# A change to a kernel

A Trainium2 kernel in raw Bass. Each change is traced through the code before it is run; then its result is given, and at the end why.

## The inputs

From the reference program:

~~~python
D_MODEL = 1024
BATCH = 1
SEQ = 1024
DEPTH = 1
DEC_BATCH = 8
DEC_SEQ = 1
PAST_LEN = 2048
PAGE_SIZE = 128
HEAD_DIM = 64
DIL_GROUPS = ((128, 1), (512, 4), (2048, 16))
N_GROUPS = 3
HEADS_PER_GROUP = 4
N_DIL_HEADS = N_GROUPS * HEADS_PER_GROUP
DIL_WIDTH = N_DIL_HEADS * HEAD_DIM
DIL_OUT = HEADS_PER_GROUP * HEAD_DIM
BLOCK = 128
POOL_WINDOWS = (2, 4, 8, 16)
POOL_GROUP = 128
POOL_WIDTH = POOL_GROUP * len(POOL_WINDOWS)
POOL_STATE = max(POOL_WINDOWS) - 1
MEM_LEN = 256
MEM_HEADS = 4
MEM_HEAD_DIM = 128
MEM_WIDTH = MEM_HEADS * MEM_HEAD_DIM
N_BUCKETS = 32
MAX_DISTANCE = 2048
D_FF = 2816
N_BRANCH = 3
IN_COLS = 3 * DIL_WIDTH + POOL_WIDTH + MEM_WIDTH + N_BRANCH * D_MODEL
EPS = 1e-6
NEG_INF = -1e30
kernel_name = "hybrid_dilated_pool_memory_decoder_step"
_drawn_inputs = setup_inputs
def setup_inputs(seed: int = 0) -> dict:
    key = jax.random.key(seed)
    ks = iter(jax.random.split(key, 40))
    f32 = jnp.float32
    def nrm(shape, scale):
        return jax.random.normal(next(ks), shape, f32) * scale
    def gain(shape):
        return 1.0 + nrm(shape, 0.1)
    D = D_MODEL
    inp = {}
    inp["x_prompt"] = nrm((BATCH, SEQ, D), 1.0)
    inp["x_sample"] = nrm((DEC_BATCH, DEC_SEQ, D), 1.0)
    for g, (win, dil) in enumerate(DIL_GROUPS):
        inp["cache_win%d_kv" % g] = nrm((DEPTH, DEC_BATCH, min(win, PAST_LEN), 2, HEADS_PER_GROUP, HEAD_DIM), 1.0)
    inp["state_pool"] = nrm((DEPTH, DEC_BATCH, POOL_STATE, POOL_WIDTH), 1.0)
    inp["cache_mem_kv"] = nrm((DEPTH, DEC_BATCH, MEM_LEN, 2, MEM_HEADS, MEM_HEAD_DIM), 1.0)
    inp["mem_prompt"] = nrm((BATCH, MEM_LEN, D), 1.0)
    inp["rel_bias"] = nrm((N_BUCKETS, N_DIL_HEADS), 0.5)
    inp["g_ffn1"] = gain((DEPTH, D))
    inp["w1_gate"] = nrm((DEPTH, D, D_FF), D ** -0.5)
    inp["w1_up"] = nrm((DEPTH, D, D_FF), D ** -0.5)
    inp["w1_down"] = nrm((DEPTH, D_FF, D), D_FF ** -0.5)
    inp["g_mix"] = gain((DEPTH, D))
    inp["w_in"] = nrm((DEPTH, D, IN_COLS), D ** -0.5)
    inp["w_pool"] = nrm((DEPTH, len(POOL_WINDOWS), POOL_GROUP, POOL_GROUP), POOL_GROUP ** -0.5)
    inp["pool_scale"] = gain((DEPTH, POOL_WIDTH))
    inp["g_mem"] = gain((DEPTH, D))
    inp["w_mem_kv"] = nrm((DEPTH, D, 2 * MEM_WIDTH), D ** -0.5)
    inp["w_oa"] = nrm((DEPTH, DIL_OUT, D), DIL_OUT ** -0.5)
    inp["w_ob"] = nrm((DEPTH, POOL_WIDTH, D), POOL_WIDTH ** -0.5)
    inp["w_oc"] = nrm((DEPTH, MEM_WIDTH, D), MEM_WIDTH ** -0.5)
    inp["w_out"] = nrm((DEPTH, D, D), D ** -0.5)
    inp["g_ffn2"] = gain((DEPTH, D))
    inp["w2_gate"] = nrm((DEPTH, D, D_FF), D ** -0.5)
    inp["w2_up"] = nrm((DEPTH, D, D_FF), D ** -0.5)
    inp["w2_down"] = nrm((DEPTH, D_FF, D), D_FF ** -0.5)
    inp["g_final"] = gain((D,))
    return inp
def setup_inputs(seed=0):
    import zlib
    import numpy as np
    out = dict(_drawn_inputs(seed))
    spreads = {}
    factors = {}
    for name, (base, spread) in spreads.items():
        noise = np.random.default_rng([zlib.crc32(name.encode()), seed]).standard_normal(out[name].shape)
        drawn = base * np.exp(spread * noise) if base else spread * noise
        out[name] = __import__('jax').numpy.asarray(drawn.astype(out[name].dtype))
    for name, factor in factors.items():
        out[name] = (out[name] * factor).astype(out[name].dtype)
    return out
~~~

## The kernel

This version passes the check below. Parts that the changes do not touch are left out, as marked.

~~~python
from contextlib import ExitStack
import math
import numpy as np
import concourse.bass as bass
from concourse import mybir
F32 = mybir.dt.float32
F32R = mybir.dt.float32r
ALU = mybir.AluOpType
ACT = mybir.ActivationFunctionType
AX_X = mybir.AxisListType.X
P = 128
D = 1024
SEQ = 1024
NS = 8
T = SEQ + NS
KD = D // P
CHUNKS = ((0, 352), (352, 352), (704, 328))
NCH = len(CHUNKS)
CH = CHUNKS[0][1]
TB = SEQ // P
F = 2816
EPS = 1e-6
G_FFN1, G_MIX, G_MEM, G_FFN2, G_FINAL = range(5)
# ... lines 24 to 26 left out
    def __init__(self, eng, sem, base=0):
        self.eng, self.sem, self.base, self.n = eng, sem, base, 0
# ... lines 29 to 37 left out
class Stage:
    def __init__(self, nc, name):
        self.nc, self.name, self.ctx = nc, name, ExitStack()
    def __enter__(self):
        return self
    def __exit__(self, *e):
        return self.ctx.__exit__(*e)
    def sbuf(self, name, shape, dt=F32):
        return self.ctx.enter_context(self.nc.sbuf_tensor(f"{self.name}_{name}", shape, dt))
    def sem(self, name):
        sem = self.nc.alloc_semaphore(f"{self.name}_{name}")
        SEMS.append(sem)
        return sem
    def block(self):
        return self.ctx.enter_context(self.nc.Block())
def chunk(c):
    return slice(CHUNKS[c][0], CHUNKS[c][0] + CHUNKS[c][1])
def width(c):
    return slice(0, CHUNKS[c][1])
class Stream:
    def __init__(self, nc, ctx):
        self.raw = ctx.enter_context(nc.sbuf_tensor("stream_raw", [P, KD, 2 * P], F32))
        self.high, self.low = ([ctx.enter_context(nc.sbuf_tensor(f"stream_{part}{t}", [P, KD, P], F32R))
                                for t in range(2)] for part in ("high", "low"))
        self.arrived = nc.alloc_semaphore("stream_arrived")
        self.rounded = nc.alloc_semaphore("stream_rounded")
        self.split = nc.alloc_semaphore("stream_split")
        self.base = 0
    def load(self, sp, n, w, col, i=None):
        if not isinstance(n, int) or n > 0:
            sp.wait_ge(self.split, 2 * n)
        first = col if i is None else col(i)
        sp.dma_start(self.raw[:, :, :], w[:, :, bass.ds(first, 2 * P)]).then_inc(self.arrived, 16)
# ... lines 71 to 83 left out
    def __init__(self, st, m, which):
        self.m, self.which = m, which
        self.high = st.sem("part_high")
        self.low = st.sem("part_low")
# ... lines 88 to 98 left out
        tok = st.sbuf("tok", [P, TB + 1, D])
        junk = st.sbuf("junk", [P, 2, D])
        stat = st.sbuf("stat", [P, 3, TB + 1])
# ... lines 102 to 105 left out
        rows = st.sbuf("table", [NG * HG, NG, 384])
# ... lines 107 to 111 left out
        turned = st.sem("turned")
        taken = st.sem("taken")
        ones_set = st.sem("ones_set")
        squared = st.sem("squared")
        shifted = st.sem("shifted")
        rooted = st.sem("rooted")
        inverted = st.sem("inverted")
# ... lines 119 to 122 left out
        m.bias_stored = st.sem("stored")
        block = st.block()
# ... lines 125 to 190 left out
            def root(s):
                b = order_b[s]
                act.wait_ge(shifted, s + 1)
                act.activation(stat[0:size(b), 1, b:b + 1], stat[0:size(b), 1, b:b + 1], ACT.Sqrt).then_inc(rooted, 1)
# ... lines 195 to 205 left out
            def shift(s):
                b = order_b[s]
                dve.wait_ge(squared, s + 1)
                dve.tensor_scalar(stat[0:size(b), 1, b:b + 1], stat[0:size(b), 0, b:b + 1], 1.0 / D, EPS, ALU.mult,
                                  ALU.add).then_inc(shifted, 1)
# ... lines 211 to 244 left out
    def __init__(self, parts, parts_from, norm=None, roots_from=NCH):
        self.parts, self.parts_from, self.norm, self.roots_from = parts, parts_from, norm, roots_from
# ... lines 247 to 249 left out
    def tensor(self, pe, c):
        if c >= self.parts_from:
            pe.wait_ge(self.parts.low, (c + 1) * KD)
        if self.norm and c == NCH - 1:
            pe.wait_ge(self.norm.rooted, NCH)
    def scalar(self, act):
        for c in range(self.parts_from, NCH):
            for k in range(KD):
                self.parts.scalar_high(act, k, c)
        for c in range(self.roots_from, NCH):
            self.norm.scalar_root(act, c)
    def vector(self, dve):
        for c in range(self.parts_from, NCH):
            for k in range(KD):
                self.parts.vector_low(dve, KD * c + k + 1, k, c)
# ... lines 265 to 270 left out
    def __init__(self, st, m, which, banks, sq=None, ssum=None):
# ... lines 272 to 275 left out
        self.squared = st.sem("squared")
        self.summed = st.sem("summed")
        self.meaned = st.sem("meaned")
        self.rooted = st.sem("rooted")
        self.inverted = st.sem("inverted")
# ... lines 281 to 285 left out
    def add(self, engine, count, parity, c):
        engine.wait_ge(self.squared, count + 1)
        engine.wait_ge(self.summed, count + 2)
        engine.tensor_tensor(self.ssum[:, chunk(c)], self.ssum[:, chunk(c)], self.sq[:, parity, width(c)],
                          ALU.add).then_inc(self.summed, 1)
# ... lines 291 to 303 left out
FT = F // P
PAIRS = FT // 2
SIDES = 2 * PAIRS
DOWN_RING = 3
# ... lines 308 to 311 left out
QW = HALF // 2
ORDER = (1, 2, 6, 5, 7, 3, 4)
BANK = {1: 0, 6: 0, 7: 0, 4: 0, 2: 1, 5: 2, 3: 3}
FRESH = (1, 2, 5, 3)
TAKES = 8
S_ORDER = {5: 0, 7: 1, 6: 2, 3: 3}
def product(pe, out, w_high, w_low, a_high, a_low, first, last):
    pe.matmul(out, w_high, a_high, start=first, stop=False)
    pe.matmul(out, w_low, a_high, start=False, stop=False)
    return pe.matmul(out, w_high, a_low, start=False, stop=last)
def columns(n, j):
    return slice(n * HALF + j * QW, n * HALF + (j + 1) * QW)
class Rights:
    def __init__(self, st, m, which):
        self.m, self.which = m, which
# ... lines 327 to 330 left out
        self.extra = self.space.enter_context(m.nc.sbuf_tensor(f"{st.name}_rights", shape, F32R))
# ... lines 332 to 362 left out
        at = self.which * KD + k_half * K2
# ... lines 364 to 367 left out
    def scalar_gained(self, act, p, k_half, n, j):
        for k in range(K2):
            act.activation(self.full(p, j)[:, k, :], self.x(k_half, n, j)[:, k, :], ACT.Copy,
                           scale=self.gain(k_half)[:, k:k + 1]).then_inc(self.gained_act, 1)
# ... lines 372 to 429 left out
    def gpsimd(self, gp, j):
        gp.wait_ge(self.combined, 3 * j + 1)
        gp.wait_ge(self.gained_act, 2 * K2 * (j + 1))
        self.difference(gp, 7, 3, 7, j, self.combined_gp)
class Lefts:
    def __init__(self, st, m, w_gate, w_up):
        self.m = m
        self.w = [w.rearrange("a (k p) f -> p (a k) f", p=P) for w in (w_gate, w_up)]
        self.sums = st.sbuf("sums", [P, 4, K2 * P])
# ... lines 439 to 444 left out
        self.rounded = st.sem("w_rounded")
        self.ready = st.sem("w_ready")
        self.base = m.raw_base
    def block(self, row, k_half):
        return self.m.stream.raw[:, k_half * K2:(k_half + 1) * K2, row * P:(row + 1) * P]
# ... lines 450 to 454 left out
    def load(self, sp, q):
        sp.wait_ge(self.ready, len(ORDER) * q)
        i, side = divmod(q, 2)
        sp.dma_start(self.m.stream.raw[:, :, :], self.w[side][:, :, i * 2 * P:(i + 1) * 2 * P]).then_inc(self.m.raw_in, 16)
# ... lines 459 to 479 left out
    def vector(self, dve, q, n):
        p = ORDER[n]
        dve.wait_ge(self.rounded, len(ORDER) * q + n + 1)
        dve.tensor_tensor(self.tiles[1][p - 1], self.source(p), self.tiles[0][p - 1].bitcast(F32), ALU.subtract
                          ).then_inc(self.ready, 1)
class Down:
    def __init__(self, st, m, w_down, hid, hid_stored):
        self.m, self.hid, self.hid_stored = m, hid, hid_stored
        self.w = w_down.rearrange("a (t p) d -> p (a t) d", p=P)
        self.raw_d = st.sbuf("raw_d", [P, DOWN_RING, D])
        self.raw_h = st.sbuf("raw_h", [P, DOWN_RING, CH])
        self.d_h, self.d_l = (st.sbuf(f"d_{part}", [P, 2, D], F32R) for part in "hl")
        self.h_h, self.h_l = (st.sbuf(f"h_{part}", [P, 2, CH], F32R) for part in "hl")
        self.arrived = [st.sem(f"down_in{n}") for n in range(DOWN_RING)]
        self.rounded = st.sem("down_rounded")
        self.ready = st.sem("down_ready")
        self.step_done = st.sem("step_done")
        self.done = st.sem("down_done")
        self.added = st.sem("down_added")
    def wait_step(self, engine, s):
        c, f = divmod(s, FT)
        if f == FT - 1:
            engine.wait_ge(self.done, (c + 1) * KD)
        else:
            engine.wait_ge(self.step_done, s + 1 - c)
    def load(self, sp, s):
# ... lines 506 to 509 left out
        for stored in self.hid_stored:
# ... lines 511 to 522 left out
    def vector(self, dve, s):
# ... lines 524 to 528 left out
        dve.tensor_tensor(self.d_l[:, s % 2, :], self.raw_d[:, s % DOWN_RING, :],
                          self.d_h[:, s % 2, :].bitcast(F32), ALU.subtract).then_inc(self.ready, 1)
    def tensor(self, pe, s, taken):
        c, f = divmod(s, FT)
        pe.wait_ge(self.ready, s + 1)
        for o in range(KD):
            if f == 0 and c == 0 and o % 4 == 0:
                pe.wait_ge(taken, TAKES * (2 * SIDES - 1 + o // 4))
            if f == 0 and c:
                pe.wait_ge(self.added, (c - 1) * KD + o + 1)
            last = product(pe, self.m.ps[:, o, width(c)], self.d_h[:, s % 2, o * P:(o + 1) * P],
                           self.d_l[:, s % 2, o * P:(o + 1) * P], self.h_h[:, s % 2, width(c)],
                           self.h_l[:, s % 2, width(c)], f == 0, f == FT - 1)
            if f == FT - 1:
                last.then_inc(self.done, 1)
        if f < FT - 1:
            last.then_inc(self.step_done, 1)
    def add(self, dve, n):
        c, o = divmod(n, KD)
# ... lines 548 to 554 stand in the diff
        hid = st.sbuf("hid", [P, 2, 4, QW])
        rights = Rights(st, m, which)
        norm = None
        if next_norm is not None:
            sums = lefts.sums[:, :, :].rearrange("p a b -> p (a b)")
            norm = Norm(st, m, next_norm, (3, 5, 6), sq=sums[:, 0:2 * CH].rearrange("p (a b) -> p a b", a=2),
                        ssum=sums[:, 2 * CH:2 * CH + T])
        product_done = st.sem("product_done")
        copied = st.sem("copied")
        taken = st.sem("taken")
        silu_done = st.sem("silu_done")
        gated = st.sem("gated")
# ... lines 567 to 573 stand in the diff
        LATE = (NCH - 1) * KD
        def group(q, j):
            return 2 * q + j
        def done(q, j, n):
            return ALL * group(q, j) + n + 1
# ... lines 579 to 581 left out
        def _(sp):
            def store(i, j):
                sp.wait_ge(taken, TAKES * (group(2 * i + 1, j) + 1))
                for row in range(2):
                    out = hid_out[:, 2 * i + row, :].rearrange("p (n c) -> p n c", n=2)[:, :, j * QW:(j + 1) * QW]
                    sp.dma_start(out, hid[:, j, 2 * row:2 * row + 2, :]).then_inc(hid_stored[j], 16)
            for q in range(SIDES):
                if q + 1 < SIDES:
                    lefts.load(sp, q + 1)
                elif then is not None:
                    sp.wait_ge(lefts.ready, ALL * SIDES)
                    stream.load(sp, stream.base, *then)
                if q % 2:
# ... lines 595 to 603 stand in the diff
        def _(pe):
            def one(q, j, n):
                g, p = group(q, j), ORDER[n]
                if j == 0:
                    pe.wait_ge(lefts.ready, ALL * q + n + 1)
                if q == 0:
                    pe.wait_ge(rights.low_done, ALL * j + n + 1)
                if n == 0 and g >= 2:
                    pe.wait_ge(taken, TAKES * (g - 1))
# ... lines 613 to 617 left out
                for k in range(K2):
                    first, last = k == 0 and p in FRESH, k == K2 - 1
                    pe.matmul(out, w_h[:, k, :], a_h[:, k, :], start=first, stop=False, skip_group_check=True)
                    pe.matmul(out, w_l[:, k, :], a_h[:, k, :], start=False, stop=False, skip_group_check=True)
                    end = pe.matmul(out, w_h[:, k, :], a_l[:, k, :], start=False, stop=last, skip_group_check=True)
                end.then_inc(product_done, 1)
            for q in range(SIDES):
                for j in range(2):
                    if rest and group(q, j) == 1:
# ... lines 627 to 632 stand in the diff
                for c in range(NCH):
                    pe.wait_ge(down.added, LATE + norm.banks[c] + 1)
                    norm.tensor_mean(pe, c, (c + 1) * KD)
        @block.scalar
        def _(act):
            def copy(q, j, n):
                g = group(q, j)
                act.wait_ge(product_done, done(q, j, 2 * n))
                if g:
                    act.wait_ge(taken, TAKES * (g - 1) + (3, 7, 5)[n])
                act.activation(part[:, n, :], bank(g, 1), ACT.Copy).then_inc(copied, 1)
            def silu(i, j, n):
                act.wait_ge(taken, TAKES * group(2 * i, j) + (3, 5, 7, 8)[n])
# ... lines 646 to 660 left out
            for n in range(ALL):
                lefts.scalar(act, 0, n, product_done)
                next(prepare)
                if rest and n == 1:
                    for c in range(rest.roots_from, NCH):
                        rest.norm.scalar_root(act, c)
            for q in range(SIDES):
                for j in range(2):
                    prepare = rights.scalar_steps(act, 1) if q == 0 and j == 0 else None
                    for n in range(ALL):
                        after(q, j, n)
                        if prepare:
# ... lines 673 to 679 stand in the diff
                norm.scalar_square(act, n, n % 2, m.x[:, o, chunk(c)], c)
                if n < LATE:
                    norm.parts.scalar_high(act, o, c)
            for s in range(2, DOWN_STEPS):
                c, f = divmod(s, FT)
                down.scalar(act, s)
                if then is not None and s in (6, 8):
                    act.wait_ge(product_done, done(SIDES - 1, 1, ALL - 1))
# ... lines 688 to 694 left out
        def _(dve):
# ... lines 696 to 699 left out
            def take(q, j, n):
                g = group(q, j)
                i, up = divmod(q, 2)
                at = TAKES * g
                def add(slot, p, at_product):
                    dve.wait_ge(product_done, done(q, j, at_product))
                    dve.wait_ge(copied, 3 * g + slot + 1)
                    dve.tensor_tensor(part[:, slot, :], part[:, slot, :], bank(g, p), ALU.add).then_inc(taken, 1)
                def scale(block, src, ready, order):
                    if ready:
                        dve.wait_ge(taken, at + ready)
                    if up:
                        dve.wait_ge(gated, 4 * (2 * i + j) + order + 1)
                    dve.tensor_tensor(hid[:, j, block, :], src, by(q, j, block), ALU.mult).then_inc(taken, 1)
# ... lines 714 to 726 left out
                if n == 6:
                    scale(1, part[:, 1, :], 6, 2)
                    dve.wait_ge(product_done, done(q, j, 6))
# ... lines 730 to 736 left out
            if rest:
                rest.vector_inverts(dve, range(NCH))
            for q in range(SIDES):
                for j in range(2):
                    prepare = rights.vector_steps(dve, 1) if q == 0 and j == 0 else None
                    for n in range(ALL):
                        take(q, j, n)
                        if prepare:
                            next(prepare)
# ... lines 746 to 753 stand in the diff
                if then is not None and s in (6, 8):
                    stream.split_low(dve, stream.base, s // 2 - 3)
                if f == 0:
                    for o in range(KD):
                        down.add(dve, (c - 1) * KD + o)
# ... lines 759 to 768 left out
        def _(gp):
            def gate(i, j, n):
# ... lines 771 to 774 left out
                gp.tensor_tensor(tile, tile, m.rstd[:, columns(block % 2, j)], ALU.mult).then_inc(gated, 1)
# ... lines 776 to 780 left out
            for q in range(SIDES):
                if q % 2 == 0:
                    for n in range(4):
                        gate(q // 2, 0, n)
                if q + 1 < SIDES:
                    lefts.gpsimd(gp, q + 1)
# ... lines 787 to 792 stand in the diff
                for n in range(LATE):
# ... lines 794 to 868 stand in the diff
DH = 64
GW = HG * DH
QKV = NG * GW
NPOOL = 4
# ... lines 873 to 877 left out
QM_COL = Z_COL + POOL_W
# ... lines 879 to 882 left out
class Product:
    def __init__(self, st, m, w, cols, pairs, then, banks=2 * NCH):
        self.banks = banks
        self.m, self.w, self.cols, self.pairs, self.then = m, w, cols, pairs, then
        self.base = m.stream.base
        self.done = st.sem("product_done")
        self.taken = st.sem("product_taken")
    def load(self, sp):
        self.m.stream.load_all(sp, self.pairs, self.w, self.cols, self.then)
    def tensor_pair(self, pe, i, ready=None, after=None, rest=None, before=None):
# ... lines 893 to 910 left out
    def tensor(self, pe, rest=None):
        with pe.Fori(0, self.pairs) as i:
            self.tensor_pair(pe, i, rest=rest)
# ... lines 914 to 916 left out
    def scalar(self, act):
        with act.Fori(0, self.pairs) as i:
            for t in range(2):
                self.scalar_next(act, i, t)
    def vector_start(self, dve):
        dve.sem_inc(self.taken, self.banks)
    def vector_pair(self, dve, i, take, after=None, before=None, more=True):
# ... lines 924 to 933 left out
    def vector(self, dve, take, rest=None):
        self.vector_start(dve)
        if rest is not None:
            rest.vector(dve)
            rest.vector_inverts(dve, range(NCH))
        with dve.Fori(0, self.pairs) as i:
            self.vector_pair(dve, i, take)
    def tensor_with(self, pe, side, rest=None):
# ... lines 942 to 953 left out
    def tensor_beside(self, pe, beside, rest=None):
# ... lines 955 to 966 left out
class Space:
    def __init__(self, tensor, size):
        self.tensor, self.size, self.at = tensor, size, 0
    def tile(self, *shape):
        n = math.prod(shape)
        flat = self.tensor[:, self.at:self.at + n]
# ... lines 973 to 983 left out
PAIR_G = [MH // 2 + 3 * g for g in range(NG + 1)]
BESIDE_SIZE = 9220
# ... lines 986 to 988 left out
def front(nc, m, i, o, w_in, then, rest):
    with Stage(nc, "front") as st:
        beside = st.sbuf("beside", [P, BESIDE_SIZE])
        first, second, third = (Space(beside, BESIDE_SIZE) for _ in range(3))
# ... lines 993 to 1006 left out
        block = st.block()
        def take(dve, i, t, c, src):
# ... lines 1009 to 1013 left out
            g, part = divmod(i - PAIR_G[0], 3)
# ... lines 1015 to 1023 left out
        def _(sp):
            for n in range(1, pairs):
                m.stream.load(sp, main.base + n, w_in, FRONT_COLS[n])
            m.stream.load(sp, main.base + pairs, *then)
        @block.tensor
        def _(pe):
# ... lines 1030 to 1040 left out
        def _(act):
# ... lines 1042 to 1094 left out
        self.bias = space.tile(HG, 2 * P)
        self.logit = space.tile(HG, 2 * P)
        self.prob = space.tile(HG, 2 * P)
        self.turned = space.tile(2, HG, P)
# ... lines 1099 to 1101 left out
class Attention:
    RING = 3
    RESULTS = 4
# ... lines 1105 to 1113 left out
        self.kv, self.bias, self.logit, self.prob = tiles.kv, tiles.bias, tiles.logit, tiles.prob
        self.turned, self.neg, self.res, self.bias_raw = tiles.turned, tiles.neg, tiles.res, tiles.bias_raw
# ... lines 1116 to 1136 left out
    def store(self, gp, dram, b, first, tile, stored):
        rows = P // self.parts
        for part in range(self.parts):
            r, l0 = divmod(b * P + part * rows, self.length)
            dst = dram.rearrange("(l r) c -> r l c", r=self.dil)[r, l0 - first:l0 - first + rows, :]
            gp.dma_start(dst, tile[part * rows:(part + 1) * rows, :]).then_inc(stored, 16)
# ... lines 1143 to 1208 left out
        first = 0 if self.blocks[b][1] else 1
# ... lines 1210 to 1216 left out
        weighed, turned, scored = self.at(u)
# ... lines 1218 to 1232 left out
        _, turned, scored = self.at(u)
# ... lines 1234 to 1263 left out
        before = b - self.RING
# ... lines 1265 to 1271 left out
        weighed, turned, scored = self.at(u)
# ... lines 1273 to 1304 left out
        src = self.m.ps[:, 3:5, :].rearrange("p a (i k) -> p (a i) k", k=2 * P)
# ... lines 1306 to 1312 left out
class MemoryKeys:
    MT = MEM // P
# ... lines 1315 to 1320 left out
        self.tok = space.tile(self.MT, D)
        self.k = space.tile(self.MT, MEM_W)
        self.turned_m = space.tile(KD, MEM)
        self.stat = space.tile(2, self.MT)
        self.tok_in = st.sem("k_tok_in")
        self.w_arrived = st.sem("k_w_arrived")
        self.squared = st.sem("k_squared")
        self.shifted = st.sem("k_shifted")
        self.rooted = st.sem("k_rooted")
        self.inverted = st.sem("k_inverted")
        self.normed = st.sem("k_normed")
        self.turned = st.sem("k_turned_sem")
        self.gained = st.sem("k_gained")
        self.done = st.sem("k_done")
        self.taken = st.sem("k_taken")
        self.kt_done = st.sem("k_kt_done")
        self.kt_taken = st.sem("k_kt_taken")
        self.stored = st.sem("k_stored")
# ... lines 1339 to 1421 left out
        self.m, self.keys, self.q, self.kt, self.v, self.scale = m, keys, q, kt, v, P ** -0.5
        self.prob = space.tile(2, MEM)
        self.turned = space.tile(self.MT, 2, P)
# ... lines 1425 to 1428 left out
        self.inverted = st.sem("m_inverted")
# ... lines 1430 to 1434 left out
        self.stored = st.sem("m_stored")
# ... lines 1436 to 1509 left out
    def store(self, gp, b):
        gp.wait_ge(self.res_taken, 2 * (b + 1))
        gp.dma_start(self.m.mem_out[:, :, b * P:(b + 1) * P], self.q[:, :, b * P:(b + 1) * P]).then_inc(self.stored, 16)
# ... lines 1513 to 1517 left out
        self.m, self.q, self.scale = m, q, P ** -0.5
        self.c_v = cache.rearrange("a n (t p) c h e -> p (a n) t c (h e)", p=P)
        self.tok = st.sbuf("tok", [NS, MEM_W])
        self.score = st.sbuf("score", [P, self.MT, NS, MH])
        self.prob = st.sbuf("prob", [self.ROWS, self.MT, P])
        self.flat = self.prob[:, :, :].rearrange("p t r -> p (t r)")
# ... lines 1524 to 1624 left out
    def scalar(self, act, u):
        if u == self.U_ROWS:
            act.wait_ge(self.maxed, 1)
            act.activation(self.flat, self.flat, ACT.Exp, bias=self.small[:, 1:2], scale=self.scale,
                           accum_out=self.small[:, 2:3]).then_inc(self.exped, 1)
# ... lines 1630 to 1636 left out
        self.prompt.stat = st.sbuf("m_stat", [P, 2, 4, 2])
    def tensor(self, pe, u):
        self.prompt.tensor(pe, u)
        self.sample.tensor(pe, u)
    def scalar(self, act, u):
        self.prompt.scalar(act, u)
        self.sample.scalar(act, u)
    def vector(self, dve, u):
        if u < self.prompt.HALVES:
            self.prompt.top(dve, u)
        self.sample.vector(dve, u)
        if u < self.prompt.HALVES:
            self.prompt.normalise(dve, u)
# ... lines 1650 to 1688 left out
        self.rounded = st.sem("late_high")
        self.split = st.sem("late_split")
        self.before = [sum((SLOTS + 1) * kt for _, kt in BRANCHES[:j]) for j in range(len(BRANCHES))]
# ... lines 1692 to 1744 left out
        late = Late(st, m, ((m.mem_out, m.s_mem, None, None),
                            (m.pool_out, m.s_pool, (pool.pool_stored, 16 * NPOOL), (pool.s_copied, 1)),
                            (m.att_out, m.s_att, (pool.att_stored, 16), (samples.att_taken, 4))))
# ... lines 1748 to 1766 left out
        block = st.block()
# ... lines 1768 to 1904 left out
            def scale(s, c):
                dve.wait_ge(gate_done, NCH * s + c + 1)
                dve.wait_ge(mixed, NCH * s + c + 1)
                scaled(dve, m, c, gate[:, c, width(c)], m.ps[:, c, width(c)]).then_inc(scaled_sem, 1)
# ... lines 1909 to 1946 left out
            def add(dve, i, t, c, src):
                x = tile_of_x(i, t, c)
                return dve.tensor_tensor(x, x, src, ALU.add)
# ... lines 1950 to 1970 left out
PAD = 16
# ... lines 1972 to 1975 left out
    STEPS = {1: (0, 0, 1, True), 2: (1, 0, 2, False), 3: (1, 2, 2, True), 4: (2, 0, 2, False), 5: (2, 2, 3, True),
             6: (3, 0, 2, False), 7: (3, 2, 4, False), 8: (3, 4, 4, True)}
# ... lines 1978 to 1985 left out
        self.sums = arena[:, Z_SIZE:Z_SIZE + SUM_SIZE].rearrange("p (j t) -> p j t", j=2)
        self.part = arena[:, 0:PART_SIZE].rearrange("p (b g c) -> p b g c", b=TB, g=NG)
# ... lines 1988 to 1993 left out
        self.first = space.tile(PAD)
# ... lines 1995 to 2002 left out
        self.turned = st.sem("p_turned")
        self.past_summed = st.sem("p_past_summed")
        self.taken = st.sem("p_taken")
        self.own = st.sem("p_pool_own")
        self.ready = st.sem("p_ready")
# ... lines 2008 to 2156 left out
class SampleAttention:
    ROWS = NS * HG
# ... lines 2159 to 2199 left out
    def load(self, gp, p):
        side, g = divmod(p, NG)
        gp.dma_start(self.cache[p % 2], self.sources[g][:, :, side, :]).then_inc(self.cache_in[p % 2], 16)
# ... lines 2203 to 2238 left out
    def tensor(self, pe, u):
        m, rows = self.m, self.ROWS
# ... lines 2241 to 2262 left out
    def weigh(self, pe, g, q):
        m, rows, p = self.m, self.ROWS, NG + g
# ... lines 2265 to 2280 left out
    def scalar(self, act, u):
        if u == self.U_ROWS + 1:
            act.wait_ge(self.maxed, 1)
            act.activation(self.flat, self.flat, ACT.Exp, bias=self.small[:, 1:2],
                           accum_out=self.small[:, 2:3]).then_inc(self.exped, 1)
    def vector(self, dve, u):
        m, rows = self.m, self.ROWS
# ... lines 2288 to 2329 left out
        if u == self.U_OUT:
            dve.wait_ge(self.weighed, NG)
            for c in range(2):
                for half in range(2):
                    part = slice(half * DH, (half + 1) * DH)
                    src = m.ps[part, 5 + c, 0:rows].rearrange("p (n h) -> p h n", h=HG)[:, 2 * c + half, :]
# ... lines 2336 to 2351 left out
def decoder_step(nc, i, o):
# ... lines 2353 to 2355 left out
    with ExitStack() as ctx:
        def sb(name, shape, dt=F32):
            return ctx.enter_context(nc.sbuf_tensor(name, shape, dt))
# ... lines 2359 to 2383 left out
        m.mem_out = nc.dram_tensor("mem_out", (P, MH, SEQ), F32).ap()
# ... lines 2385 to 2392 left out
        with nc.sbuf_tensor("x", [P, KD * T], F32) as m.x_flat:
            m.x = m.x_flat[:, :].rearrange("p (k t) -> p k t", k=KD)
            load_tokens(nc, m, i, gains, w_gate1[:, :, 0:2 * P])
            rest = ffn(nc, m, "ffn1", G_FFN1, i["w1_gate"], i["w1_up"], i["w1_down"], None, G_MIX, (w_in, QM_COL))
            clear_semaphores(nc, rest.semaphores() + [m.bias_stored])
            m.outer = outer_space.enter_context(nc.sbuf_tensor("outer", [P, OUTER_SIZE], F32, side="right"))
# ... lines 2399 to 2406 stand in the diff
    exact = N_BUCKETS // 2
    if n < exact:
        return n
    return min(exact + int(np.log(n / exact) / np.log(MAX_DISTANCE / exact) * (N_BUCKETS - exact)), N_BUCKETS - 1)
def constants():
    onehot = np.zeros((N_BUCKETS, 2, NG, REACH + 1), np.float32)
    for g, (_, dil) in enumerate(GROUPS):
# ... lines 2414 to 2440 left out
~~~

## The check

Each version is built for the chip and then run in the instruction-level simulator with its race detector on. The run must end, and the outputs must be finite and agree with the reference within bounds. A version can fail by a data race, a semaphore race, a deadlock, NaN or inf, wrong values, a read of memory that it has not written, or a refusal by the build. The simulator fills memory that was never written with NaN and refuses most reads of bytes that still belong to an earlier tile. The race detector takes semaphore waits and drains, with what follows from them, as order. Queue order serves between TensorE's matmuls and transposes, except in the row-tile case below; on another engine it does not order a compute instruction's write after an earlier compute instruction's read, whatever the distance. It also counts as data races, when nothing orders them, two engines on one PSUM bank and 32-partition quadrant, reads included; two matmuls from different row tiles of one tiling mode into one bank and quadrant; and two Pool instructions in which different Q7 cores both read or both write the same 16 partitions, the cores being counted from each operand's start partition. A wait on an engine's compute instruction covers its earlier compute instructions. Most reads of SBUF or PSUM bytes last written under another tensor's name are refused, padding included.

## Change 1, to the kernel above

~~~diff
--- before.py
+++ after.py
@@ -548,7 +548,251 @@
         dve.wait_ge(self.done, n + 1)
         dve.scalar_tensor_tensor(self.m.x[:, o, chunk(c)], self.m.ps[:, o, width(c)], 0.5, self.m.x[:, o, chunk(c)],
                                  ALU.mult, ALU.add).then_inc(self.added, 1)
-def ffn(nc, m, name, which, w_gate, w_up, w_down, rest, next_norm, then):
+class Finish:
+    CHUNKS = ((0, 384), (384, 384), (768, 264))
+    HALF_O = KD // 2
+    STEPS = 2 * NCH * FT
+    RING = 4
+    DEEP = 3
+    WIDE = CHUNKS[0][1]
+    BLOCKS = TB + 1
+    LATE = 6
+    SPLIT = TB
+    TOKS = 3
+    TURN, SQUARE, ROOT, SCALE = 0, 4, 5, 7
+    PLACES = {2: (0, 1), 3: (2,), 4: (3, 4), 5: (5,)}
+    STARTS = (3, 7)
+    BANKS = (4, 6, 0, 4, 6, 0, 2, 0, 4)
+    def __init__(self, st, m, w_down, hid, hid_stored, lefts, g_final, y_prompt, y_sample):
+        self.m, self.hid, self.hid_stored = m, hid, hid_stored
+        self.w = w_down.rearrange("a (t p) d -> p (a t) d", p=P)
+        self.g_final, self.ys = g_final, y_sample.rearrange("n a d -> (n a) d")
+        self.yp = y_prompt.rearrange("a (b p) d -> p (a b) d", p=P)
+        half = D // 2
+        self.raw_d = st.sbuf("raw_d", [P, self.RING, half])
+        self.raw_h = st.sbuf("raw_h", [P, self.RING, self.WIDE])
+        self.d_h, self.d_l = (st.sbuf(f"d_{part}", [P, self.DEEP, half], F32R) for part in "hl")
+        self.end_h, self.end_l = (st.sbuf(f"end_{part}", [P, self.WIDE], F32R) for part in "hl")
+        self.tok = st.sbuf("tok", [P, self.TOKS, D])
+        self.stat = st.sbuf("stat", [P, 4, self.BLOCKS])
+        self.gain = lefts.sums[:, 0:2, :].rearrange("p a b -> p (a b)")
+        self.d_in = [st.sem(f"f_d_in{n}") for n in range(self.RING)]
+        self.h_in = [st.sem(f"f_h_in{n}") for n in range(self.RING)]
+        self.gain_in = st.sem("f_gain_in")
+        self.rounded = st.sem("f_rounded")
+        self.ready = st.sem("f_ready")
+        self.step_done = st.sem("f_step_done")
+        self.done = st.sem("f_done")
+        self.added = st.sem("f_added")
+        self.turned = st.sem("f_turned")
+        self.turned_half = st.sem("f_turned_half")
+        self.squared = st.sem("f_squared")
+        self.squared_half = st.sem("f_squared_half")
+        self.shifted = st.sem("f_shifted")
+        self.rooted = st.sem("f_rooted")
+        self.inverted = st.sem("f_inverted")
+        self.normed = st.sem("f_normed")
+        self.out_done = [st.sem(f"f_out_done{n}") for n in range(self.TOKS)]
+    def chunk(self, c):
+        return slice(self.CHUNKS[c][0], self.CHUNKS[c][0] + self.CHUNKS[c][1])
+    def width(self, c):
+        return slice(0, self.CHUNKS[c][1])
+    def operand(self, part, f):
+        if f == FT - 1:
+            return (self.end_h, self.end_l)[part]
+        flat = (self.m.uh, self.m.ul)[part][:, :, :].rearrange("p k t -> p (k t)")
+        return flat[:, f * self.WIDE:(f + 1) * self.WIDE]
+    def rounds(self, s):
+        r, f = divmod(s, FT)
+        return r // 2 * 3 * FT + (2 * FT + f + 1 if r % 2 else 2 * (f + 1))
+    def wait_step(self, engine, s):
+        r, f = divmod(s, FT)
+        if f == FT - 1:
+            engine.wait_ge(self.done, (r + 1) * self.HALF_O)
+        else:
+            engine.wait_ge(self.step_done, s + 1 - r)
+    def load_d(self, sp, s):
+        r, f = divmod(s, FT)
+        if s >= self.RING:
+            sp.wait_ge(self.ready, s - self.RING + 1)
+        at = r % 2 * (D // 2)
+        sp.dma_start(self.raw_d[:, s % self.RING, :], self.w[:, f, at:at + D // 2]).then_inc(self.d_in[s % self.RING], 16)
+    def load_h(self, gp, n):
+        c, f = divmod(n, FT)
+        if n >= self.RING:
+            before_c, before_f = divmod(n - self.RING, FT)
+            gp.wait_ge(self.ready, 2 * before_c * FT + before_f + 1)
+        for stored in self.hid_stored:
+            gp.wait_ge(stored, 32 * (f // 2 + 1))
+        gp.dma_start(self.raw_h[:, n % self.RING, self.width(c)], self.hid[:, f, self.chunk(c)]
+                     ).then_inc(self.h_in[n % self.RING], 16)
+    def scalar(self, act, s):
+        r, f = divmod(s, FT)
+        c = r // 2
+        if r % 2 == 0:
+            n = c * FT + f
+            act.wait_ge(self.h_in[n % self.RING], 16 * (n // self.RING + 1))
+            if c:
+                self.wait_step(act, s - FT)
+            act.activation(self.operand(0, f)[:, self.width(c)], self.raw_h[:, n % self.RING, self.width(c)], ACT.Copy
+                           ).then_inc(self.rounded, 1)
+        act.wait_ge(self.d_in[s % self.RING], 16 * (s // self.RING + 1))
+        if s >= self.DEEP:
+            self.wait_step(act, s - self.DEEP)
+        act.activation(self.d_h[:, s % self.DEEP, :], self.raw_d[:, s % self.RING, :], ACT.Copy).then_inc(self.rounded, 1)
+    def vector(self, dve, s):
+        r, f = divmod(s, FT)
+        c = r // 2
+        if r % 2 == 0:
+            n = c * FT + f
+            dve.wait_ge(self.rounded, self.rounds(s) - 1)
+            dve.tensor_tensor(self.operand(1, f)[:, self.width(c)], self.raw_h[:, n % self.RING, self.width(c)],
+                              self.operand(0, f)[:, self.width(c)].bitcast(F32), ALU.subtract)
+        dve.wait_ge(self.rounded, self.rounds(s))
+        dve.tensor_tensor(self.d_l[:, s % self.DEEP, :], self.raw_d[:, s % self.RING, :],
+                          self.d_h[:, s % self.DEEP, :].bitcast(F32), ALU.subtract).then_inc(self.ready, 1)
+    def tensor(self, pe, s, taken):
+        r, f = divmod(s, FT)
+        c, half = divmod(r, 2)
+        pe.wait_ge(self.ready, s + 1)
+        if f == 0 and c == 0:
+            pe.wait_ge(taken, TAKES * (2 * SIDES - 1 + half))
+        if f == 0 and r - 1 in self.PLACES:
+            pe.wait_ge(self.normed, self.PLACES[r - 1][-1] + 1)
+        for n in range(self.HALF_O):
+            o = half * self.HALF_O + n
+            if f == 0 and c:
+                pe.wait_ge(self.added, (c - 1) * KD + o + 1)
+            last = product(pe, self.m.ps[:, o, self.width(c)], self.d_h[:, s % self.DEEP, n * P:(n + 1) * P],
+                           self.d_l[:, s % self.DEEP, n * P:(n + 1) * P], self.operand(0, f)[:, self.width(c)],
+                           self.operand(1, f)[:, self.width(c)], f == 0, f == FT - 1)
+            if f == FT - 1:
+                last.then_inc(self.done, 1)
+        if f < FT - 1:
+            last.then_inc(self.step_done, 1)
+    def add(self, dve, n):
+        c, o = divmod(n, KD)
+        dve.wait_ge(self.done, n + 1)
+        dve.scalar_tensor_tensor(self.m.x[:, o, self.chunk(c)], self.m.ps[:, o, self.width(c)], 0.5,
+                                 self.m.x[:, o, self.chunk(c)], ALU.mult, ALU.add).then_inc(self.added, 1)
+    def block_at(self, s, phase):
+        r, f = divmod(s, FT)
+        for place, b in enumerate(self.PLACES.get(r, ())):
+            if f == self.STARTS[place] + phase:
+                return b
+        return None
+    def rows(self, b):
+        return slice(0, P if b < TB else NS)
+    def flat(self, b):
+        return self.m.ps[self.rows(b), self.BANKS[b]:self.BANKS[b] + 2, :].rearrange("p a f -> p (a f)")
+    def turn(self, pe, b, ks):
+        c = min(b // 3, NCH - 1)
+        for k in ks:
+            pe.wait_ge(self.added, KD * c + k + 1 if b >= self.LATE else KD * (c + 1))
+            last = pe.transpose(self.m.ps[self.rows(b), self.BANKS[b] + k // 4, (k % 4) * P:(k % 4 + 1) * P],
+                                self.m.x[:, k, b * P:min((b + 1) * P, T)], self.m.ident[:, :])
+        return last
+    def square(self, act, b, cols, at):
+        if b >= self.TOKS:
+            act.wait_ge(self.out_done[b % self.TOKS], 16 * (b // self.TOKS))
+        return act.activation(self.tok[self.rows(b), b % self.TOKS, cols], self.flat(b)[:, cols], ACT.Square,
+                              accum_out=self.stat[self.rows(b), at, b:b + 1])
+    def square_whole(self, act, b):
+        act.wait_ge(self.turned, b + 1)
+        self.square(act, b, slice(0, D), 0).then_inc(self.squared, 1)
+    def root(self, act, b):
+        rows = self.rows(b)
+        act.wait_ge(self.squared, b + 1)
+        bias = self.m.eps[rows, :]
+        if self.LATE <= b < self.SPLIT:
+            act.wait_ge(self.shifted, b - self.LATE + 1)
+            bias = self.stat[rows, 3, b:b + 1]
+        act.activation(self.stat[rows, 1, b:b + 1], self.stat[rows, 0, b:b + 1], ACT.Sqrt, bias=bias, scale=1.0 / D
+                       ).then_inc(self.rooted, 1)
+    def scale(self, dve, b):
+        rows = self.rows(b)
+        dve.wait_ge(self.rooted, b + 1)
+        dve.reciprocal(self.stat[rows, 2, b:b + 1], self.stat[rows, 1, b:b + 1]).then_inc(self.inverted, 1)
+        dve.wait_ge(self.inverted, b + 1)
+        if b == 0:
+            dve.wait_ge(self.gain_in, 16)
+        dve.scalar_tensor_tensor(self.tok[rows, b % self.TOKS, :], self.flat(b), self.stat[rows, 2, b:b + 1],
+                                 self.gain[rows, :], ALU.mult, ALU.mult).then_inc(self.normed, 1)
+    def store(self, sp, b):
+        sp.wait_ge(self.normed, b + 1)
+        src = self.tok[self.rows(b), b % self.TOKS, :]
+        sp.dma_start(self.yp[:, b, :] if b < TB else self.ys, src).then_inc(self.out_done[b % self.TOKS], 16)
+    def sync(self, sp, lefts_ready):
+        for s in range(self.RING):
+            self.load_d(sp, s)
+        sp.wait_ge(*lefts_ready)
+        sp.dma_start(self.gain, self.g_final.partition_broadcast(P)).then_inc(self.gain_in, 16)
+        for s in range(self.RING, self.STEPS + self.RING):
+            if s < self.STEPS:
+                self.load_d(sp, s)
+            b = self.block_at(s - self.RING, self.SCALE)
+            if b is not None:
+                self.store(sp, b)
+        for b in range(self.LATE, self.BLOCKS):
+            self.store(sp, b)
+        for n in range(self.TOKS):
+            sp.wait_ge(self.out_done[n], 16 * len(range(n, self.BLOCKS, self.TOKS)))
+    def gpsimd(self, gp, free):
+        gp.wait_ge(*free)
+        for n in range(NCH * FT):
+            self.load_h(gp, n)
+    def tensor_all(self, pe, taken):
+        for s in range(self.STEPS):
+            self.tensor(pe, s, taken)
+            b = self.block_at(s, self.TURN)
+            if b is not None:
+                self.turn(pe, b, range(KD)).then_inc(self.turned, 1)
+            if s == self.STEPS - 3:
+                for b in range(self.LATE, self.SPLIT):
+                    if b == self.SPLIT - 1:
+                        pe.wait_ge(self.normed, self.LATE)
+                    self.turn(pe, b, range(self.HALF_O)).then_inc(self.turned_half, 1)
+        for b in range(self.LATE, self.SPLIT):
+            self.turn(pe, b, range(self.HALF_O, KD)).then_inc(self.turned, 1)
+        self.turn(pe, TB, range(KD)).then_inc(self.turned, 1)
+    def scalar_all(self, act, first):
+        for s in range(first, self.STEPS):
+            self.scalar(act, s)
+            b = self.block_at(s, self.SQUARE)
+            if b is not None:
+                self.square_whole(act, b)
+            b = self.block_at(s, self.ROOT)
+            if b is not None:
+                self.root(act, b)
+        early, late = slice(0, D // 2), slice(D // 2, D)
+        for b in range(self.LATE, self.SPLIT):
+            act.wait_ge(self.turned_half, b - self.LATE + 1)
+            self.square(act, b, early, 3).then_inc(self.squared_half, 1)
+        for b in range(self.LATE, self.SPLIT):
+            act.wait_ge(self.turned, b + 1)
+            self.square(act, b, late, 0).then_inc(self.squared, 1)
+            self.root(act, b)
+        self.square_whole(act, TB)
+        self.root(act, TB)
+    def vector_all(self, dve, first):
+        for s in range(first, self.STEPS):
+            self.vector(dve, s)
+            r, f = divmod(s, FT)
+            if f == 0 and r:
+                for n in range(self.HALF_O):
+                    self.add(dve, (r - 1) * self.HALF_O + n)
+            b = self.block_at(s, self.SCALE)
+            if b is not None:
+                self.scale(dve, b)
+        for b in range(self.LATE, self.SPLIT):
+            dve.wait_ge(self.squared_half, b - self.LATE + 1)
+            dve.tensor_scalar(self.stat[:, 3, b:b + 1], self.stat[:, 3, b:b + 1], 1.0 / D, EPS, ALU.mult, ALU.add
+                              ).then_inc(self.shifted, 1)
+        for n in range(self.HALF_O):
+            self.add(dve, (2 * NCH - 1) * self.HALF_O + n)
+        for b in range(self.LATE, self.BLOCKS):
+            self.scale(dve, b)
+def ffn(nc, m, name, which, w_gate, w_up, w_down, rest, next_norm, then, outputs=None):
     with Stage(nc, name) as st:
         lefts = Lefts(st, m, w_gate, w_up)
         part = st.sbuf("part", [P, 3, QW])
@@ -567,7 +811,12 @@
         hid_stored = [st.sem(f"hid_stored{j}") for j in range(2)]
         hid_out = nc.dram_tensor(f"{name}_hid_out", (P, FT, T), F32).ap()
         rights.space.close()
-        down = Down(st, m, w_down, hid_out, hid_stored)
+        last = 2 * SIDES * len(ORDER)
+        down = finish = None
+        if outputs is None:
+            down = Down(st, m, w_down, hid_out, hid_stored)
+        else:
+            finish = Finish(st, m, w_down, hid_out, hid_stored, lefts, *outputs)
         block = st.block()
         stream = m.stream
         ALL = len(ORDER)
@@ -595,9 +844,12 @@
                     store(q // 2, 0)
                     if q == SIDES - 1:
                         sp.wait_ge(product_done, done(q, 0, ALL - 1))
-                        for s in range(DOWN_RING):
+                        for s in range(DOWN_RING if down else 0):
                             down.load(sp, s)
                     store(q // 2, 1)
+            if finish:
+                finish.sync(sp, (lefts.ready, ALL * SIDES))
+                return
             for s in range(DOWN_RING, DOWN_STEPS):
                 down.load(sp, s)
         @block.tensor
@@ -627,6 +879,9 @@
                         rest.tensor(pe, NCH - 1)
                     for n in range(ALL):
                         one(q, j, n)
+            if finish:
+                finish.tensor_all(pe, taken)
+                return
             for s in range(DOWN_STEPS):
                 down.tensor(pe, s, taken)
             if norm:
@@ -673,7 +928,11 @@
                             next(prepare)
                     if q == SIDES - 1 and j == 1:
                         for s in range(2):
-                            down.scalar(act, s)
+                            (down or finish).scalar(act, s)
+            if finish:
+                act.wait_ge(product_done, last)
+                finish.scalar_all(act, 2)
+                return
             def normed(n):
                 c, o = divmod(n, KD)
                 act.wait_ge(down.added, n + 1)
@@ -746,8 +1005,11 @@
                         if j and q + 1 < SIDES:
                             lefts.vector(dve, q + 1, n)
                         if q == SIDES - 1 and j == 1 and n == 5:
-                            down.vector(dve, 0)
-            down.vector(dve, 1)
+                            (down or finish).vector(dve, 0)
+            (down or finish).vector(dve, 1)
+            if finish:
+                finish.vector_all(dve, 2)
+                return
             for s in range(2, DOWN_STEPS):
                 c, f = divmod(s, FT)
                 down.vector(dve, s)
@@ -787,6 +1049,8 @@
                 if q % 2 == 0:
                     for n in range(4):
                         gate(q // 2, 1, n)
+            if finish:
+                finish.gpsimd(gp, (product_done, done(SIDES - 1, 0, ALL - 1)))
             if norm:
                 gp.wait_ge(lefts.ready, ALL * SIDES)
                 norm.pool_clear(gp)
@@ -794,75 +1058,6 @@
                     norm.add(gp, n, n % 2, n // KD)
         m.raw_base += SIDES
     return Rest(norm.parts, NCH - 1, norm, 0) if norm else None
-def final(nc, m, g_final, y_prompt, y_sample):
-    BLOCKS = TB + 1
-    with Stage(nc, "final") as st:
-        tok = st.sbuf("tok", [P, BLOCKS, D])
-        junk = st.sbuf("junk", [P, 2, D])
-        gain = st.sbuf("gain", [P, D])
-        stat = st.sbuf("stat", [P, 3, BLOCKS])
-        gain_in = st.sem("gain_in")
-        turned = st.sem("turned")
-        squared = st.sem("squared")
-        shifted = st.sem("shifted")
-        rooted = st.sem("rooted")
-        inverted = st.sem("inverted")
-        normed = st.sem("normed")
-        out_done = st.sem("out_done")
-        block = st.block()
-        yp = y_prompt.rearrange("a (b p) d -> p (a b) d", p=P)
-        def rows(b):
-            return slice(0, P if b < TB else NS)
-        def flat(b):
-            return m.ps[rows(b), 2 * (b % 4):2 * (b % 4) + 2, :].rearrange("p a f -> p (a f)")
-        @block.tensor
-        def _(pe):
-            for b in range(BLOCKS):
-                if b >= 4:
-                    pe.wait_ge(normed, b - 3)
-                for k in range(KD):
-                    last = pe.transpose(m.ps[rows(b), 2 * (b % 4) + k // 4, (k % 4) * P:(k % 4 + 1) * P],
-                                        m.x[:, k, b * P:min((b + 1) * P, T)], m.ident[:, :])
-                last.then_inc(turned, 1)
-        @block.scalar
-        def _(act):
-            def square(b):
-                act.wait_ge(turned, b + 1)
-                if b >= 2:
-                    act.wait_ge(squared, b - 1)
-                act.activation(junk[rows(b), b % 2, :], flat(b), ACT.Square,
-                               accum_out=stat[rows(b), 0, b:b + 1]).then_inc(squared, 1)
-            square(0)
-            for b in range(BLOCKS):
-                if b + 1 < BLOCKS:
-                    square(b + 1)
-                act.wait_ge(shifted, b + 1)
-                act.activation(stat[rows(b), 1, b:b + 1], stat[rows(b), 1, b:b + 1], ACT.Sqrt).then_inc(rooted, 1)
-        @block.vector
-        def _(dve):
-            dve.wait_ge(gain_in, 16)
-            def shift(b):
-                dve.wait_ge(squared, b + 1)
-                dve.tensor_scalar(stat[rows(b), 1, b:b + 1], stat[rows(b), 0, b:b + 1], 1.0 / D, EPS, ALU.mult,
-                                  ALU.add).then_inc(shifted, 1)
-            shift(0)
-            for b in range(BLOCKS):
-                if b + 1 < BLOCKS:
-                    shift(b + 1)
-                dve.wait_ge(rooted, b + 1)
-                dve.reciprocal(stat[rows(b), 2, b:b + 1], stat[rows(b), 1, b:b + 1]).then_inc(inverted, 1)
-                dve.wait_ge(inverted, b + 1)
-                dve.scalar_tensor_tensor(tok[rows(b), b, :], flat(b), stat[rows(b), 2, b:b + 1], gain[rows(b), :],
-                                         ALU.mult, ALU.mult).then_inc(normed, 1)
-        @block.sync
-        def _(sp):
-            sp.dma_start(gain[:, :], g_final.partition_broadcast(P)).then_inc(gain_in, 16)
-            for b in range(TB):
-                sp.wait_ge(normed, b + 1)
-                sp.dma_start(yp[:, b, :], tok[:, b, :]).then_inc(out_done, 16)
-            sp.wait_ge(normed, BLOCKS)
-            sp.dma_start(y_sample.rearrange("n a d -> (n a) d"), tok[0:NS, TB, :]).then_inc(out_done, 16)
-            sp.wait_ge(out_done, 16 * BLOCKS)
 GROUPS = ((128, 1), (512, 4), (2048, 16))
 NG = len(GROUPS)
 HG = 4
@@ -2399,8 +2594,8 @@
             front(nc, m, i, o, w_in, (w_in, GATE_COL + 2 * D), rest)
         clear_semaphores(nc)
         rest = blend(nc, m, i, o, w_in, w_o, w_out, G_FFN2, w_gate2[:, :, 0:2 * P])
-        ffn(nc, m, "ffn2", G_FFN2, i["w2_gate"], i["w2_up"], i["w2_down"], rest, None, None)
-        final(nc, m, i["g_final"], o["y_prompt"], o["y_sample"])
+        ffn(nc, m, "ffn2", G_FFN2, i["w2_gate"], i["w2_up"], i["w2_down"], rest, None, None,
+            (i["g_final"], o["y_prompt"], o["y_sample"]))
 N_BUCKETS = 32
 MAX_DISTANCE = 2048
 def rel_bucket(n):
~~~

### Trace

1. Hunks in order.
- Hunk 1 adds class `Finish`. It has three chunks of 384/384/264 and new tiles `raw_d`, `raw_h`, `d_h`, `d_l`, `end_h`, `end_l`, `tok` and `stat`. It reuses `m.uh`/`m.ul` for rounded `hid` and `lefts.sums` for the gain, takes semaphores `f_*`, and uses all PSUM banks. `ffn` gains `outputs=None`.
- Hunk 2 chooses `Down` or `Finish` after `rights.space.close()`.
- Hunk 3 (sync) makes the early `down.load` loop empty when `down` is None, then calls `finish.sync` after the loop over q.
- Hunk 4 (tensor) calls `finish.tensor_all`.
- Hunk 5 (scalar) calls `(down or finish).scalar(act, s)` for s 0 and 1 in the last group, then waits for `last` and calls `scalar_all`.
- Hunk 6 (vector) calls `(down or finish).vector(dve, 0)` at n == 5 of the last group, vector(1) after the loop, then `vector_all`.
- Hunk 7 (gpsimd) calls `finish.gpsimd` with the `hid` loads.
- Hunk 8 removes `final`, with its waits and stores. Hunk 9 passes the outputs to `ffn2`.

2. Shapes in `Finish`. 384+384+264 = 1032 = T. `STEPS` = 2·3·22 = 132. `operand` for f = 20 ends at 21·384 = 8064, and `m.uh` seen as k by t is 8·1032 = 8256 if its shape is [P, KD, T] (its allocation is left out). f = 21 goes to `end_h`/`end_l`. A 384-column fp32 output is 1536 bytes, inside one 2 KiB bank. These bounds hold.

3. Space. The new tiles are 2048 + 1536 + 3072 + 768 + 3072 + 36 = 10532 floats per partition. The `Down` tiles they replace take 3072 + 1056 + 4096 + 1408 = 9632. Growth is 900 floats, about 3.5 KiB, while `final` with its 9·1024 `tok` was a separate stage. The full total needs left-out lines, so no refusal can be derived here.

4. Round counts. Does `rounds` match the increments? For r = 0, step f does two activations on `rounded`, so step 0 gives 2 and `rounds(0)` = 2. For r = 1, f = 0: 44 + 1 = 45 and `rounds(22)` = 2·22 + 0 + 1 = 45. For r = 2, f = 0: 66 + 2 = 68 and the formula gives 66 + 2 = 68. The counts agree.

5. Early writes into `m.uh`/`m.ul`. Steps 0 and 1 write flat columns 0:768 before `act.wait_ge(product_done, last)`. Are the last group's right operands still there? One right tile is K2·QW = 4·258 = 1032 columns, so 0:768 would lie in a single tile if tiles are laid row by row. The mapping in `Rights` stands in left-out lines, so this stays open. It matters only if those steps get to run.

6. Who feeds step 0? `finish.scalar(act, 0)`: n = 0, so it waits `self.h_in[0]` for 16, copies `raw_h` and increments `rounded` to 1. It then waits `self.d_in[0]` for 16 before the copy into `d_h`, which brings `rounded` to 2. `h_in[0]` comes from Pool: after `product_done` reaches done(21, 0, 6), `load_h(gp, 0)` needs both `hid_stored` at 32, the stores of pair 0. Those complete long before. The `hid` half of step 0 therefore arrives.

7. Who feeds `d_in[0]`? Only `load_d`, called only from `finish.sync`. Where does `sync` stand on the sync queue? For q = 21 the sequence is `store(10, 0)`, then `sp.wait_ge(product_done, done(q, 0, ALL - 1))`, then `range(DOWN_RING if down else 0)`, which is empty, then `store(q // 2, 1)`, and only then `finish.sync`. So the first weight load stands behind the wait in `store(10, 1)`: `sp.wait_ge(taken, TAKES * (group(2 * i + 1, j) + 1))` = 8·(group(21, 1) + 1) = 8·44 = 352. In the version before, three `down.load` calls stood in front of that wait.

8. Can `taken` reach 352 without `d_in[0]`? The Vector stream in group 43 (q = 21, j = 1) runs `take(q, j, n)` for n = 0 to 6. In trip n = 5, after the take, it runs `(down or finish).vector(dve, 0)`. That first waits `rounded` for `rounds(0) - 1` = 1 and can pass, then waits `rounds(0)` = 2. Value 2 is the `d_h` copy on the Scalar engine, which needs `d_in[0]`.
The take of trip n = 6 follows in program order on that engine: `if n == 6: scale(1, part[:, 1, :], 6, 2)`, and `scale` ends in `.then_inc(taken, 1)`. Each group makes 8 increments (`TAKES`; `silu` waits for up to 8 in its group), and at least this one comes in trip 6. Before trip 6 `taken` is thus at most 351.

9. The cycle, written out.
- SP waits `taken` ≥ 352 in `store(10, 1)` and has not issued `load_d(sp, 0)`.
- ACT waits `d_in[0]` ≥ 16 in `finish.scalar(act, 0)`.
- DVE waits `rounded` ≥ 2 in `finish.vector(dve, 0)` and has not issued the n = 6 take.

Could another party break it? `taken` is incremented only by the Vector takes in the printed lines; `f_d_in0` only by `load_d`; `f_rounded` only by `scalar`. Pool issues only `hid` loads, and its ring stops at the fifth, since `ready` stays 0. TensorE finishes its group products, but `finish.tensor` for s = 0 waits `ready` for 1. Nothing else feeds these counters. The Trainium skill's page on hangs names exactly this kind of unsatisfiable set of semaphore waits as a first cause of a kernel-level hang.

10. Might the Scalar stream pass earlier? Its two early steps stand after the n loop of the last group, and even if they ran sooner, `d_in[0]` would still need SP. The engine timing does not matter, since every schedule reaches the same three waits.

11. Remaining places, briefly. Blocks 0 to 5 are turned at f = 3 or 7 in rounds 2 to 5, into the four banks that the other half does not accumulate in: r = 2 writes banks 0–3 and `BANKS[0]` = 4, `BANKS[1]` = 6; r = 3 writes 4–7 and block 2 uses bank 0. `tensor` at the next round waits `normed`, which guards the next round's matmuls. The two `activation` writes to `stat` columns 0 and 3 are separate. `tensor_scalar` on `stat[:, 3, b]` waits `squared_half`. The gain load waits `lefts.ready` for its full count before it overwrites `sums`. None of this runs before the stall.

12. Weighing. The stall in step 9 is certain on every schedule, because the first `raw_d` load was moved behind a store that needs the take following `vector(0)`. The possible overlap in step 5 rests on unseen lines and is ranked below it. The forecast is that the run stops late in `ffn2` with SP, ACT and DVE waiting on each other.

Verdict before the run: it deadlocks (chance of passing: 4 in 100).

### Result

The version deadlocked.

~~~text
DeadlockException: Deadlock detected!
simulate(): machine quiescent with 9 timeline(s) still parked — deadlock:
  Core 0: DVE waits for ACT, ACT waits for SP, SP waits for DVE.
  The program has branches, so an instruction said to be still to come may never run.
  Core 0: DVE is stuck at I-29257 (TensorTensor, kernel.py:652): ffn2_f_rounded (Sem200) is 1 and must be >= 2. ACT I-27241 (Activation, kernel.py:642) would add 1, but ACT is stuck at it; 196 more instructions would add to it.
  Core 0: ACT is stuck at I-27241 (Activation, kernel.py:642): ffn2_f_d_in0 (Sem191) is 0 and must be >= 16. SP I-20006 (DMACopy, kernel.py:619) would add 16, but comes 2 instructions after I-20004, where SP is stuck; 32 more instructions would add to it.
  Core 0: SP is stuck at I-20004 (DMACopy, kernel.py:836): ffn2_taken (Sem186) is 350 and must be >= 352. DVE I-29260 (TensorTensor, kernel.py:972) would add 1, but comes 2 instructions after I-29257, where DVE is stuck; 1 more instruction would add to it.
  Core 0: PE is stuck at I-24331 (EventSemaphore, just before kernel.py:319): ffn2_f_ready (Sem201) is 0 and must be >= 1. DVE I-29257 (TensorTensor, kernel.py:652) would add 1, but DVE is stuck at it; 131 more instructions would add to it.
  Core 0: PL is stuck at I-30119 (EventSemaphore, just before kernel.py:6
~~~

## Trying a fix

Steps 7 to 9 found this fault. In the message `ffn2_f_d_in0` is 0 and must be 16, `ffn2_f_rounded` is 1 of 2, and `ffn2_taken` is 350 of 352. The ring's first weight loads must come before `store(10, 1)`, where `Down` has them.

~~~diff
--- before.py
+++ after.py
@@ -724,6 +724,4 @@
         sp.dma_start(self.yp[:, b, :] if b < TB else self.ys, src).then_inc(self.out_done[b % self.TOKS], 16)
     def sync(self, sp, lefts_ready):
-        for s in range(self.RING):
-            self.load_d(sp, s)
         sp.wait_ge(*lefts_ready)
         sp.dma_start(self.gain, self.g_final.partition_broadcast(P)).then_inc(self.gain_in, 16)
@@ -845,6 +843,9 @@
                     if q == SIDES - 1:
                         sp.wait_ge(product_done, done(q, 0, ALL - 1))
-                        for s in range(DOWN_RING if down else 0):
-                            down.load(sp, s)
+                        for s in range(DOWN_RING if down else finish.RING):
+                            if down:
+                                down.load(sp, s)
+                            else:
+                                finish.load_d(sp, s)
                     store(q // 2, 1)
             if finish:
~~~

The four loads wait only for group 42's products, so `d_in` fills, `rounded` reaches 2 and the last takes follow. Each load is still issued once. `raw_d` now takes 2048 floats, inside the 3072 that `Down` likely loaded at the same place after the same wait. The remaining risks are the early writes to `m.uh` and `m.ul`, whose layout is left out, and the finishing code, which has not run yet. Chance of passing: 77 in 100.

The patched version passed the check.

The run confirms that the four early `load_d` calls end the deadlock and that nothing behind it fails the check; a chip was not tried. This is a cure: it adds no wait and keeps the whole change. "The four loads wait only for group 42's products" is false: they also stand behind `store(q // 2, 0)`, which waits for `taken` at 8·43 = 344. The `raw_d` placement rested on left-out lines.

## Why change 1 failed

The deciding rule comes from the code and the message: each engine's stream stops at an unmet wait, so an instruction behind it cannot meet another engine's wait. Before the change three `down.load` calls stood ahead of `store(q // 2, 1)`. The Trainium skill's page on hangs lists an unsatisfiable set of semaphore waits as a cause, so a chip would hang too (not run).

The trace in hindsight. Steps 7 to 9 decided it, and they hold. The bound of at most 351 in step 8 fits the message. Step 5 rested on left-out lines of `Rights` and was left open. The patched version keeps those early writes into `m.uh` and `m.ul` and passed the simulator check with its race detector on; their place in the tiles of `Rights` is still not printed, and no chip was run. Step 11 words the banks wrongly: the early blocks go into the four banks that the current half does not accumulate in, which are the other half's banks. The bank numbers that it gives are right. The total in step 3 was also left open; the build went through, so space was not refused.

To carry over. When a change moves an instruction that another engine waits for behind a wait on its own queue, as here a first load behind a store's wait, follow that wait to its last increment. Check that the engine making the increment does not first need the moved instruction, directly or through any other engine.
